# A change to a kernel

A Trainium2 kernel in raw Bass. Each change is traced through the code before it is run; then its result is given, and at the end why.

## The inputs

From the reference program:

~~~python
D_MODEL = 1024
BATCH = 1
SEQ = 256
DEPTH = 1
D_CONV = D_MODEL
CONV_WIDTH = 3
N_HEADS = 16
HEAD_DIM = 64
D_ATTN = N_HEADS * HEAD_DIM
ATTN_PATTERNS = ((128, 1), (512, 4), (2048, 16))
QB = 128
IN_COLS = 4 * D_CONV + 4 * D_ATTN + 2 * D_MODEL
EPS = 1e-6
DEPTH_2 = 2
N_MEM = 256
MAIN_W = 3 * D_MODEL // 4
N_HEADS_2 = MAIN_W // HEAD_DIM
MEM_HEADS = 4
MEM_W = D_MODEL - MAIN_W
MEM_HEAD_DIM = MEM_W // MEM_HEADS
MIX_W = MAIN_W + MEM_W
NSA_KV_HEADS = 1
NSA_KV_W = NSA_KV_HEADS * HEAD_DIM
CMP_LEN = 32
CMP_STRIDE = 16
CMP_HIDDEN = 4 * HEAD_DIM
SLC_BLOCK = 64
SLC_TOPK = 16
WINDOW = 512
NSA_Q_CHUNK = 64
FORCE_SCORE = 1.0e4
MOBA_BLOCK = 256
MOBA_TOPK = 3
MOBA_Q_CHUNK = 8
REL_BUCKETS = 32
REL_MAX_DIST = 128
D_FF = 2816
CONV_W = 3
N_A = DEPTH_2 // 2
N_B = DEPTH_2 - N_A
ALPHA = (2.0 * DEPTH_2) ** 0.25
BETA = (8.0 * DEPTH_2) ** -0.25
LN_EPS = 1e-5
NEG_INF = -1e30
TINY = 1e-30
A_IN = sum(A_IN_SIZES)
B_IN_SIZES = (MAIN_W, MEM_W)
B_IN = sum(B_IN_SIZES)
def setup_inputs(seed=0):
    out = dict(first_inputs(seed))
    for name, value in second_inputs(seed + 1).items():
        if name != "x":
            out[name + "_2"] = value
    return out
def setup_inputs(seed=0):
    import zlib
    import numpy as np
    out = dict(_drawn_inputs(seed))
    spreads = {}
    factors = {'norm_g': 3.77,
     'b_merge': 8.0,
     'final_g': 2.834,
     'a_cmp_pe_k_2': 8.0,
     'a_cmp_w1_k_2': 3.04,
     'a_cmp_w2_k_2': 3.168,
     'a_cmp_pe_v_2': 5.93,
     'a_w_mem_kv_2': 2.859,
     'b_w_mem_kv_2': 2.878,
     'ffn_conv_b_2': 8.0}
    for name, (base, spread) in spreads.items():
        noise = np.random.default_rng([zlib.crc32(name.encode()), seed]).standard_normal(out[name].shape)
        drawn = base * np.exp(spread * noise) if base else spread * noise
        out[name] = jnp.asarray(drawn.astype(out[name].dtype))
    for name, factor in factors.items():
        out[name] = (out[name] * factor).astype(out[name].dtype)
    return out
~~~

## The kernel

This version passes the check below. Parts that the changes do not touch are left out, as marked.

~~~python
from contextlib import ExitStack
import numpy as np
import concourse.bass as bass
from concourse import mybir
F32 = mybir.dt.float32
F32R = mybir.dt.float32r
BF16 = mybir.dt.bfloat16
ALU = mybir.AluOpType
ACT = mybir.ActivationFunctionType
AX = mybir.AxisListType
P = 128
T = 256
NT = T // P
D = 1024
KT = D // P
DH = 64
PAIRS1 = 8
PAIRS2 = 6
NCMP = 15
# ... lines 20 to 29 left out
CAUSAL = P + T
# ... lines 31 to 49 left out
PAIR_BANK = (5, 6, 4, 5, 6, 7, 6, 6, 6, 6)
# ... lines 51 to 54 left out
WARM_PAIR = 6
# ... lines 56 to 58 left out
def pair_at(n):
    return B_CMP + 3 * n + 2 if n < CMP_BLOCKS // 2 else B_CMP + CMP_BLOCKS + n
def slot_of(b):
    return b % RING
class Chain:
    def __init__(self, engine, sem, per=0):
        self.engine, self.sem, self.per, self.n, self.i = engine, sem, per, 0, 0
# ... lines 66 to 73 left out
def build_program(nc, a):
    ctx = ExitStack()
    with ctx:
# ... lines 77 to 80 left out
        bank = [ctx.enter_context(nc.psum_tensor(f"bank{n}", [P, 512], F32)) for n in range(4)]
# ... lines 82 to 98 left out
        oh, ol = mixh[:, 0], mixl[:, 0]
# ... lines 100 to 109 left out
        v_s = sb("v_s", [P, NT, P])
        ks2 = sb("ks2", [P, CMP + T])
        kw2 = sb("kw2", [P, T])
        vc = sb("vc", [48, DH])
# ... lines 114 to 119 left out
        w2 = sb("w2", [P, 2, 2, DH])
# ... lines 121 to 123 left out
        pt = sb("pt", [P, 2, 2, 512])
        scc = sb("scc", [P, 2, NT, 16])
        prc = [sb(f"prc{n}", [P, NT, 2, 32]) for n in range(2)]
        ptc = sb("ptc", [48, T])
# ... lines 128 to 131 left out
        rg = sb("rg", [P, 12])
# ... lines 133 to 145 left out
        xf = pt[:, :, :, :].rearrange("p b a (s t) -> p (b a s) t", s=2)
        blk = pt[:, 0, 0, :].rearrange("p (s l n) -> p s l n", s=2, l=16)
# ... lines 148 to 150 left out
        prs = [pr, memf[:, :, :].rearrange("p (b h s) t -> p b h (s t)", b=2, h=2)]
# ... lines 152 to 164 left out
        S = {}
        norms = ["n0", "n1", "n2", "n3", "n4", "n5"]
        per_norm = {"sum": 2, "mean": 2, "var": 2, "rstd": 2, "z": 4, "x": 2, "half": 1, "off": 2,
                    "turned": KT, "xf": 6, "xf_act": 2, "xh": KT, "xl": KT}
# ... lines 169 to 174 left out
        def turned_x(nm, k):
            bk = bank[{"n0": (0, 1, 2, 3), "n3": (0, 1, 2, 4)}.get(nm, (4, 5, 6, 7))[k // 2]]
            return bk[:, (k % 2) * T:(k % 2 + 1) * T]
# ... lines 178 to 180 left out
        for ph in ("p1", "p3", "p5", "pm3", "pm5"):
            for what in ("s", "max", "exp", "prob", "turned", "pt_act", "pt_dve", "o", "oh", "ol"):
# ... lines 183 to 186 left out
        for what in ("xc", "tz", "yc", "yc_h", "ta", "ya", "ya_h"):
            S["p1", what] = sem(f"p1_{what}")
        for ph in ("p2", "f0", "f1"):
            for what in ("free_a", "m", "mh", "ml", "base", "g"):
                S[ph, what] = sem(f"{ph}_{what}")
# ... lines 192 to 198 stand in the diff
            return slice(0, P) if t == 0 else slice(P, CAUSAL)
        @block.sync
        def _(sp):
            def load(b, slot):
                sp.dma_start(raw[slot][:, :, :], a["stream"][bass.ds(b, 1)].rearrange(
# ... lines 204 to 207 left out
            for b in range(RING):
                load(b, slot_of(b))
# ... lines 210 to 220 left out
            for b in range(N_BLOCKS // RING * RING, N_BLOCKS):
                sp.wait_ge(split_l, b - RING + 1)
                load(b, slot_of(b))
# ... lines 224 to 228 left out
        def _(pool):
# ... lines 230 to 232 left out
            pool.affine_select(out=ident[:, :], in_=ident[:, :], compare_op=ALU.not_equal, fill=1.0,
# ... lines 234 to 236 left out
            def rstd(nm, t, eps):
                norm_wait(pool, nm, "var", t + 1)
                chain.link(pool.tensor_scalar(st[:, 8 + t:9 + t], st[:, 6 + t:7 + t], 1.0 / D, eps,
                                              ALU.mult, ALU.add))
# ... lines 241 to 255 left out
            def pick_values(i):
                if not isinstance(i, int) or i:
                    pool.wait_ge(S["p1", "o"], i)
                pool.tensor_copy(v_s[:, :, :], v_all[:, :, bass.ds(i * P, P)]).then_inc(v_pair, 1)
# ... lines 260 to 272 left out
            def skewed_rows(i):
                return bass.AP(rel_rows.tensor, 2 * i * RELW + 1, [[1, P], [RELW, 2], [1, BIASW]])
            pool.wait_ge(S["p1", "max"], 4 * PAIRS1)
            relative("p3", 0, 12)
            for t in range(NT):
                rstd("n1", t, EPS_RMS)
# ... lines 279 to 290 stand in the diff
                        c = 8 + 2 * h + t
                        p = prc[i % 2][:, t, h, 0:NCMP]
                        pool.tensor_scalar(p, p, rg[:, c:c + 1], None, ALU.mult).then_inc(S["p3", "prob_pool"], 1)
            norm_wait(pool, "n1", "x", 2)
            load_gb(a["ln1_g_2"][0], a["ln1_b_2"][0])
            for nm, g, b, row in (("n2", "ln2_g_2", "ln2_b_2", 0),
# ... lines 297 to 309 left out
        def _(act):
# ... lines 311 to 314 left out
            def refill(i, b, per=RING):
# ... lines 316 to 318 left out
                make_high(slot_of(b), i * (per // RING) + ((b + RING) // RING + 1))
# ... lines 320 to 327 left out
            def norm_high(nm, g, b):
                shift = [0.0 if b is None else gbt[:, b, k:k + 1] for k in range(KT)]
                for k in range(KT):
                    norm_wait(act, nm, "turned", k // 2 * 2 + 2)
# ... lines 332 to 338 left out
            def exps(ph, branch, h, causal=True, to=pr):
                for t in range(NT):
                    c = branch * 4 + h * 2 + t
                    cols = s384(t) if causal else slice(t * T, (t + 1) * T)
# ... lines 343 to 363 left out
            def first(i):
# ... lines 365 to 385 left out
                act.wait_ge(S["p1", "turned"], i * 2 + 1)
                act.activation(pt[:, 0, 0, 0:CAUSAL], bank[5][:, 0:CAUSAL], ACT.Copy
# ... lines 388 to 445 left out
            def pt_evac(ph, want, dst, src):
                act.wait_ge(S[ph, "turned"], want)
                act.activation(dst, src, ACT.Copy).then_inc(S[ph, "pt_act"], 1)
# ... lines 449 to 456 left out
            def finish(ph, r0):
                if ph == "pm3":
                    pt_evac(ph, 1, pt[:, 0, 0, :], bank[2][:, :])
                refill(0, r0)
                refill(0, r0 + 1)
                if ph != "pm3":
                    pt_evac(ph, 1, pt[:, 0, 0, :], bank[2][:, :])
# ... lines 464 to 468 left out
                pt_evac(ph, 3, pt[:, 0, 0, :], bank[2][:, :])
# ... lines 470 to 476 left out
            act.activation(ks2[0:DH, CMP:], bank[1][0:DH, 0:T], ACT.Copy).then_inc(S["p3", "free_act"], 1)
            act.activation(ks2[DH:P, CMP:], bank[1][0:DH, 0:T], ACT.Copy).then_inc(S["p3", "free_act"], 1)
            act.activation(kw2[0:DH, :], bank[1][DH:P, 0:T], ACT.Copy).then_inc(S["p3", "free_act"], 1)
            act.activation(kw2[DH:P, :], bank[1][DH:P, 0:T], ACT.Copy).then_inc(S["p3", "free_act"], 1)
# ... lines 481 to 487 left out
            def queries(i):
                n = QUERY_BLOCK[i]
                act.wait_ge(used, pair_at(n) + 1)
                act.activation(qall[:, i, :], bank[PAIR_BANK[n]][:, 0:T], ACT.Copy, scale=-0.125
                               ).then_inc(S["p3", "q"], 1)
                refill(0, pair_at(n))
            for n in range(4):
# ... lines 495 to 498 left out
                else:
                    refill(0, pair_at(n))
# ... lines 501 to 503 left out
            refill(0, pair_at(4))
            act.wait_ge(S["p3", "w2"], 1)
            act.activation(ks2[0:DH, 0:CMP], bank[3][0:DH, 128:144], ACT.Copy).then_inc(S["p3", "cmp"], 1)
            act.activation(ks2[DH:P, 0:CMP], bank[3][0:DH, 128:144], ACT.Copy).then_inc(S["p3", "cmp"], 1)
# ... lines 508 to 510 left out
            def branch_exps(i, br, heads=(0, 1)):
                for h in heads:
                    act.wait_ge(S["p3", "max"], i * 12 + (br * 4 + 2 * h + 2))
                    exps("p3", br, h, to=prs[i % 2])
            def compressed_exps(i):
# ... lines 516 to 518 left out
                for h in range(2):
                    for t in range(NT):
                        c = 8 + 2 * h + t
                        act.activation(prc[i % 2][:, t, h, 0:NCMP], scc[:, h, t, 0:NCMP], ACT.Exp,
                                       bias=mx[:, c:c + 1], scale=-1.0, accum_out=den[:, c:c + 1]
                                       ).then_inc(S["p3", "exp"], 1)
            branch_exps(0, 0)
            branch_exps(0, 1)
            compressed_exps(0)
# ... lines 528 to 544 stand in the diff
                else:
                    memory_exps("pm3", 0)
                if i + 4 < PAIRS2:
                    queries(i + 4)
                elif i < 4:
                    refill(0, pair_at(6 + i))
# ... lines 551 to 608 left out
            def moba(i):
# ... lines 610 to 616 left out
                if i:
                    pt_evac("p5", 2 * i - 1, pt[:, 0, 0, 0:CAUSAL], bank[5][:, 0:CAUSAL])
# ... lines 619 to 633 left out
            pt_evac("p5", 2 * PAIRS2 - 1, pt[:, 0, 0, 0:CAUSAL], bank[5][:, 0:CAUSAL])
# ... lines 635 to 644 left out
        def _(dve):
# ... lines 646 to 650 left out
            def refill(i, b, per=RING):
                if isinstance(i, int) and b + per * i + RING >= N_BLOCKS:
                    return
                make_low(slot_of(b), i * per + (b + RING + 1))
            def low(dst, src, high, s):
                dve.tensor_tensor(dst, src, high, ALU.subtract).then_inc(s, 1)
            def norm_x(nm, g, b, between=None):
                def fetch(k):
                    if nm in ("n0", "n3") or k < 4:
                        norm_wait(dve, nm, "xh", k // 2 * 2 + 2)
                    else:
                        norm_wait(dve, nm, "turned", k // 2 * 2 + 2)
                    ps = turned_x(nm, k)
                    if b is None:
                        dve.tensor_scalar(xf[:, k, :], ps, gbt[:, g, k:k + 1], None, ALU.mult
                                          ).then_inc(S[nm, "xf"], 1)
                    else:
                        dve.tensor_scalar(xf[:, k, :], ps, gbt[:, g, k:k + 1], gbt[:, b, k:k + 1],
                                          ALU.mult, ALU.add).then_inc(S[nm, "xf"], 1)
# ... lines 670 to 692 left out
            def norm_sum(nm, last_block, alpha, centred, x_from, fill=(), soon=None):
                fill = list(fill)
                if x_from:
                    norm_wait(dve, x_from, "x", 2)
                for t in range(NT):
# ... lines 698 to 704 left out
                    if centred:
                        chain.link(ins)
                        dve.tensor_scalar(st[:, 4 + t:5 + t], st[:, t:t + 1], -1.0 / D, None,
                                          ALU.mult).then_inc(S[nm, "mean"], 1)
# ... lines 709 to 712 left out
                if nm == "n5":
# ... lines 714 to 719 left out
                    for t in range(NT):
                        norm_wait(dve, nm, "off", t + 1)
                        norm_wait(dve, nm, "rstd", t + 1)
                        dve.scalar_tensor_tensor(out=x_tok[:, t, :], in0=x_tok[:, t, :],
                                                 scalar=st[:, 10 + t:11 + t], in1=gb[:, 1, :],
                                                 op0=ALU.mult, op1=ALU.add).then_inc(S[nm, "z"], 2)
                    return
                for t in range(NT):
                    norm_wait(dve, nm, "rstd", t + 1)
                    norm_wait(dve, nm, "mean" if centred else "sum", t + 1)
                    for n in range(2):
                        part = z[:, t, n * 512:(n + 1) * 512]
                        if centred:
                            dve.tensor_scalar(part, part, st[:, 4 + t:5 + t], st[:, 10 + t:11 + t],
                                              ALU.add, ALU.mult).then_inc(S[nm, "z"], 1)
                        else:
                            dve.tensor_scalar(part, part, st[:, 10 + t:11 + t], None,
                                              ALU.mult).then_inc(S[nm, "z"], 1)
# ... lines 738 to 763 left out
            def scale_probs(ph, branch, h, factor, causal=True, p=pr):
                for t in range(NT):
                    c = branch * 4 + h * 2 + t
                    cols = s384(t) if causal else slice(t * T, (t + 1) * T)
                    dve.tensor_scalar(p[:, branch, h, cols], p[:, branch, h, cols],
                                      factor[:, c:c + 1], None, ALU.mult).then_inc(S[ph, "prob"], 1)
# ... lines 770 to 778 left out
            for t in range(NT):
                norm_wait(dve, "n0", "rstd", t + 1)
                for n in range(2):
                    part = slice(n * 512, (n + 1) * 512)
                    dve.tensor_scalar(z[:, t, part], x_tok[:, t, part], st[:, 10 + t:11 + t], None,
                                      ALU.mult).then_inc(S["n0", "z"], 1)
# ... lines 785 to 796 left out
            def first(i):
# ... lines 798 to 830 left out
                dve.wait_ge(S["p1", "turned"], i * 2 + 2)
                dve.tensor_copy(pt[:, 0, 1, 0:CAUSAL], bank[6][:, 0:CAUSAL]).then_inc(S["p1", "pt_dve"], 1)
                dve.wait_ge(S["p1", "free_dve"], i * 4 + 7)
                dve.wait_ge(S["p1", "tz"], i + 1)
                dve.scalar_tensor_tensor(out=t_f[:, :], in0=t_c[:, :], scalar=1.0, in1=bank[2][:, 0:T],
                                         op0=ALU.add, op1=ALU.mult).then_inc(S["p1", "free_dve"], 1)
                dve.wait_ge(S["p1", "free_dve"], i * 4 + 8)
                dve.scalar_tensor_tensor(out=t_e[:, :], in0=t_f[:, :], scalar=0.5, in1=t_b[:, :],
                                         op0=ALU.mult, op1=ALU.mult).then_inc(S["p1", "yc"], 1)
# ... lines 840 to 842 left out
                dve.scalar_tensor_tensor(out=t_f[:, :], in0=t_d[:, :], scalar=1.0, in1=bank[0][:, 0:T],
                                         op0=ALU.add, op1=ALU.mult).then_inc(S["p1", "free_dve"], 1)
# ... lines 845 to 850 left out
                dve.scalar_tensor_tensor(out=t_g[:, :], in0=bank[7][:, 0:T], scalar=0.5, in1=t_f[:, :],
                                         op0=ALU.mult, op1=ALU.mult).then_inc(S["p1", "ya"], 1)
# ... lines 853 to 879 left out
            def part_low(i, c):
                dve.wait_ge(S["p2", "mh"], i + 1)
                dve.scalar_tensor_tensor(out=ml[:, c, :], in0=t_c[:, :], scalar=0.5, in1=mh[:, c, :].bitcast(F32),
                                         op0=ALU.mult, op1=ALU.subtract).then_inc(S["p2", "ml"], 1)
# ... lines 884 to 902 left out
            norm_sum("n1", B_KM0 - 1, 1.0, False, None, fill=[B_KM0 - 1, B_KM0], soon=B_KM0 - 2)
# ... lines 904 to 911 left out
            def memory_probs(ph, j):
                dve.wait_ge(S[ph, "exp"], 4 * j + 4)
                chain.link(dve.reciprocal(rden[:, 0:4], den[:, 0:4]))
                for h in range(2):
                    scale_probs(ph, 0, h, rden, causal=False)
            def finish(ph, r0):
                def transposed(j):
                    dve.wait_ge(S[ph, "turned"], 2 * j + 2)
                    dve.tensor_copy(pt[:, 0, 1, :], bank[3][:, :]).then_inc(S[ph, "pt_dve"], 1)
# ... lines 921 to 951 left out
            for s in range(2):
                for par in range(2):
                    src = bank[0][s * DH:(s + 1) * DH, 0:T].rearrange("p (n l) -> p l n", l=16)
                    for lo in range(2):
                        dst = blk[par * DH:(par + 1) * DH, s, 8 * lo:8 * lo + 8, 0:NCMP]
                        taps = pe_kv[par * DH:(par + 1) * DH, s, 8 * lo:8 * lo + 8].unsqueeze(2)
                        ins = dve.tensor_tensor(dst, src[:, par:16:2, lo:lo + NCMP],
                                                taps.to_broadcast([DH, 8, NCMP]), ALU.add)
                        if (s, par, lo) != (1, 1, 1):
                            ins.then_inc(S["p3", "parts"], 1)
# ... lines 962 to 971 left out
            dve.tensor_copy(v_s[:, :, :], vg[:, :, 0:P]).then_inc(S["p3", "free_dve"], 1)
            dve.wait_ge(S["p3", "free_act"], 5)
            dve.tensor_scalar(g_nsa[:, :, :], t_c[:, 72:144].rearrange("p (t g) -> p t g", t=NT), 0.5, 0.5,
                              ALU.mult, ALU.add).then_inc(S["p3", "gate"], 1)
            refill(0, b + 3)
            def filler(i):
                n = FILL_BLOCK[i]
                bk = bank[PAIR_BANK[n]]
                dve.wait_ge(used, pair_at(n) + 1)
                if i < 2:
                    dve.tensor_scalar(qall[:, PAIRS2 + i, :], bk[:, 0:T], -0.125, None, ALU.mult
                                      ).then_inc(S["p3", "fill"], 1)
                elif i == 3:
                    dve.tensor_copy(vm[:, :, :], bk[:, :].rearrange("p (t c) -> p t c", t=NT)
                                    ).then_inc(S["p3", "fill"], 1)
                refill(0, pair_at(n))
            def branch_mins(i):
                dve.wait_ge(S["p3", "bias_in"], i * 16 + 16)
                for br in range(2):
                    for h in range(2):
                        dve.wait_ge(S["p3", "s"], i * 4 + (2 * br + h + 1))
                        score_min("p3", br, h, bank[2 * br + h], NO_KEY, CMP if br == 0 else 0)
                for h in range(2):
                    for t in range(NT):
                        c = 8 + 2 * h + t
                        first_key = (P if t == 0 else 0) + CMP_LEN - 1
                        last_at = BIASW - 1 - (first_key + CMP_STRIDE * (NCMP - 1))
                        dve.tensor_tensor_reduce(
                            scc[:, h, t, 0:NCMP], bank[h][:, (CMP + P) * t:(CMP + P) * t + NCMP],
                            bias[:, h, last_at:BIASW - first_key:CMP_STRIDE][:, ::-1],
                            1.0, NO_KEY, ALU.add, ALU.min, mx[:, c:c + 1]).then_inc(S["p3", "max"], 1)
            def branch_probs(i, n):
                gate = g_nsa[:, :, i * 6:i * 6 + 6].rearrange("p t (h r) -> p r h t", r=3)
                c = slice(4 * n, 4 * n + 4)
                dve.wait_ge(S["p3", "exp"], i * 12 + 4 * n + 4)
                chain.link(dve.tensor_scalar(deng[:, c], den[:, c], TINY, None, ALU.max))
                chain.link(dve.reciprocal(rden[:, c], deng[:, c]))
                if i and n:
                    dve.wait_ge(S["p3", "prob_pool"], 8 * (i - 1) + 4 * n)
# ... lines 1011 to 1020 stand in the diff
                    dve.wait_ge(used, cmp_block(2 * n + 1) + 1)
                    dve.tensor_copy(hid_rows, bank[3][0:16, :]).then_inc(S["p3", "hid_out"], 1)
                refill(0, cmp_block(2 * n + 1))
                if n == FILL_BLOCK[0]:
                    filler(0)
                else:
                    refill(0, pair_at(n))
# ... lines 1028 to 1055 stand in the diff
                elif i < 4:
                    filler(i)
                o_low("p3", i, i, 7)
            for i in range(PAIRS2):
                nsa(i)
            finish("pm3", B_ROWS0)
            norm_sum("n2", B_KM - 1, ALPHA, True, "n1", fill=[B_KM - 1, B_KM], soon=B_KM - 2)
            norm_x("n2", 2, 3)
            refill(0, B_KM + 1)
            def ffn(ph, layer, b0, nm):
                cf = Chain(dve, dchf[layer], 1)
                def taps(i, c):
                    cf.begin(i)
                    dve.wait_ge(S[ph, "base"], i + 1)
                    cf.link(dve.scalar_tensor_tensor(out=t_a[:, 1:T], in0=bank[2 * c][:, 0:T - 1],
                                                     scalar=convf[:, layer, bass.ds(i, 1), 1], in1=t_a[:, 1:T],
                                                     op0=ALU.mult, op1=ALU.add))
                    dve.scalar_tensor_tensor(out=t_a[:, 2:T], in0=bank[2 * c][:, 0:T - 2],
                                             scalar=convf[:, layer, bass.ds(i, 1), 0], in1=t_a[:, 2:T],
                                             op0=ALU.mult, op1=ALU.add).then_inc(S[ph, "free_a"], 1)
                    cf.end()
                def gated(i, b, c):
                    dve.wait_ge(used, b)
                    dve.wait_ge(S[ph, "g"], i + 1)
                    dve.tensor_tensor(t_c[:, :], bank[2 * c + 1][:, 0:T], t_b[:, :], ALU.mult
# ... lines 1081 to 1106 left out
            norm_sum("n3", B_VM - 1, ALPHA, True, "n2", fill=[B_VM - 1, B_VM], soon=B_VM - 2)
# ... lines 1108 to 1116 left out
            def moba(i):
                b = B_QK + 2 * i
                refill(0, b)
                if i:
                    dve.wait_ge(S["p5", "turned"], 2 * i)
                    dve.tensor_copy(pt[:, 0, 1, 0:CAUSAL], bank[6][:, 0:CAUSAL]).then_inc(S["p5", "pt_dve"], 1)
# ... lines 1123 to 1129 left out
                for h in range(2):
                    scale_probs("p5", 0, h, rden)
# ... lines 1132 to 1137 left out
            dve.wait_ge(S["p5", "turned"], 2 * PAIRS2)
            dve.tensor_copy(pt[:, 0, 1, 0:CAUSAL], bank[6][:, 0:CAUSAL]).then_inc(S["p5", "pt_dve"], 1)
# ... lines 1140 to 1150 left out
        def _(pe):
            def stationary(slot, out, mov_h, mov_l, k0=0, k1=KT, split=0):
                for k in range(k0, k1):
                    if split and k == 0:
                        pe.matmul(out[:, 0:split], wh[slot][:, k, :], mov_h(k)[:, 0:split], start=True, stop=False)
                        pe.matmul(out[:, split:T], wh[slot][:, k, :], mov_h(k)[:, split:T], start=False, stop=False)
                    else:
                        pe.matmul(out, wh[slot][:, k, :], mov_h(k), start=k == 0, stop=False)
                    pe.matmul(out, wh[slot][:, k, :], mov_l(k), start=False, stop=False)
                    last = pe.matmul(out, wl[slot][:, k, :], mov_h(k), start=False, stop=k == KT - 1)
                if k1 == KT:
                    last.then_inc(used, 1)
            def two_stationary(b, nm):
                ready(b + 2)
                for k in range(KT):
                    norm_wait(pe, nm, "xh", k + 1)
                    for n in range(2):
                        out, s = bank[n][:, 0:T], slot_of(b + n)
                        pe.matmul(out, wh[s][:, k, :], xh[:, k, :], start=k == 0, stop=False)
                        pe.matmul(out, wl[s][:, k, :], xh[:, k, :], start=False, stop=False)
                for k in range(KT):
                    x_ready(nm)(k)
                    for n in range(2):
                        last = pe.matmul(bank[n][:, 0:T], wh[slot_of(b + n)][:, k, :], xl[:, k, :],
# ... lines 1175 to 1224 left out
            def last_rows(b, first, second, half, first_made=(), second_made=()):
# ... lines 1226 to 1232 left out
                row_tile(slot_of(b + 1), *second, 0, False, True).then_inc(half, 1)
                row_tile(slot_of(b), *first, 1, False, False).then_inc(used, 1)
                row_tile(slot_of(b + 1), *second, 1, False, True).then_inc(used, 1)
            def ready(b):
                pe.wait_ge(split_l, b)
            def xm(k):
                return xh[:, k, :]
            def xml(k):
                return xl[:, k, :]
            def turn_x(nm, t):
                for k in range(KT):
# ... lines 1244 to 1246 left out
                    if t == NT - 1:
                        ins.then_inc(S[nm, "turned"], 1)
# ... lines 1249 to 1257 left out
            def turn_p(out, p, s):
                for c in range(3):
                    last = pe.transpose(out[:, c * P:(c + 1) * P], p[:, c * P:(c + 1) * P], ident[:, :])
                if s is not None:
                    last.then_inc(s, 1)
            def pv(h, v, p, start, stop):
                r = slice(h * DH, (h + 1) * DH)
                pe.matmul(bank[7][r, 0:T], v(0), p[:, 0:T], start=start, stop=False)
                return pe.matmul(bank[7][r, P:T], v(1), p[:, T:CAUSAL], start=False, stop=stop)
            def values(i, h):
                return lambda t: v_both[:, t, i * P + h * DH:i * P + (h + 1) * DH]
            def warm_up(count, bk=bank[3]):
                for _ in range(count):
                    pe.matmul(bk[:, :], zeros[:, 0:P], zeros[:, :], start=True, stop=True)
            pe.wait_ge(set_up, 5)
            warm_up(WARM_SETUP)
# ... lines 1274 to 1276 left out
            for k in range(KT):
                ready(k + 1)
                x_rows("n0", slot_of(k), [(k, 0, t, n) for t in range(NT) for n in range(2)],
# ... lines 1280 to 1284 left out
            def first(i):
# ... lines 1286 to 1288 left out
                for p, (kind, free, per, count) in enumerate(plan):
                    ready(i * PER1 + (B_FIRST + p + 1))
                    pe.wait_ge(free, i * per + count)
                    stationary(slot_of(B_FIRST + p), bank[p % 3][:, 0:T], xm, xml, split=P if kind == "ga" else 0)
# ... lines 1293 to 1297 left out
                    if kind == "zc":
                        for h in range(2):
                            pe.wait_ge(S["p1", "prob"], i * 4 + (2 * h + 2))
                            turn_p(bank[5 + h], pr[:, 0, h, :], S["p1", "turned"])
                    if kind == "gc":
                        pe.wait_ge(S["p1", "pt_act"], i + 1)
                        pe.wait_ge(S["p1", "pt_dve"], i + 1)
                        pe.wait_ge(v_pair, i + 1)
                        pv(0, lambda t: v_s[:, t, 0:DH], pt[:, 0, 0, :], True, True)
                        pv(1, lambda t: v_s[:, t, DH:P], pt[:, 0, 1, :], True, True).then_inc(S["p1", "o"], 1)
# ... lines 1308 to 1310 left out
            def mix(which, slot, bk, split=0):
                stationary(slot, bk[:, 0:T], lambda k: mixh[:, which, k, :], lambda k: mixl[:, which, k, :],
                           split=split)
            def batches(ph, b0, count, column, half):
# ... lines 1315 to 1317 left out
                def row_made(b, i, c, start=False):
                    ready(b)
                    pe.wait_ge(S[ph, "ml"], i + 1)
                    row(slot_of(b0 + (4 if start else 4 - c)), mh[:, c, :], ml[:, c, :], start, False)
                def four(j):
                    for n in range(4):
                        ready(j * 6 + (b0 + n))
                        column_free(j * 2, n)
                        column(n, slot_of(b0 - 1 + n), SPLIT if n == 0 else 0)
# ... lines 1327 to 1336 left out
            for n, made in enumerate((((dch1, 6 * PAIRS1 - 1), (p1d, 4 * PAIRS1 + 5)),
# ... lines 1338 to 1342 left out
                mix(n % 2, slot_of(B_MIX + n), bank[n])
            batches("p2", B_MIX, KT, lambda n, slot, split: mix(n % 2, slot, bank[n], split), S["n1", "half"])
            def memory_keys(b, nm):
                def keys(n, k0=0, k1=KT):
                    ready(b + n + 1)
                    stationary(slot_of(b + n), bank[2 + n][:, 0:T], lambda k: memh[:, k, :], lambda k: meml[:, k, :],
# ... lines 1349 to 1360 left out
            for n in range(2):
                ready(b + n + 3)
                wide(slot_of(b + n + 2), n, bank[2], xh, xl)
            pe.wait_ge(S["p3", "blkl"], 1)
            def compress(n):
# ... lines 1366 to 1368 left out
                sl = slot_of(cmp_block(n))
# ... lines 1370 to 1375 left out
                    last = pe.matmul(out, blkl[:, s, l2, :], hw, start=False, stop=l2 == 15)
                last.then_inc(used, 1)
            def pair_block(n):
                ready(pair_at(n) + 1)
                bk = bank[PAIR_BANK[n]]
# ... lines 1381 to 1387 stand in the diff
                if n == 3:
                    pe.wait_ge(S["p3", "q"], 1)
                pair_block(n)
            pe.wait_ge(S["p3", "hid_out"], 1)
            for s in range(2):
# ... lines 1393 to 1400 left out
            for hf in range(2):
                pe.matmul(bank[3][0:DH, 128:144], w2[:, 0, hf, :], hid[:, 0, hf, :],
# ... lines 1403 to 1407 left out
            warm_up(WARM_SCORES, bank[7])
# ... lines 1409 to 1411 left out
            def pair_scores(i):
                q = qall[:, i, :]
                pe.wait_ge(S["p3", "q"], i + 1)
                if i:
                    pe.wait_ge(S["p3", "max"], 12 * i)
                for br, keys in enumerate((ks2, kw2)):
# ... lines 1418 to 1428 stand in the diff
            def memory_scores(ph, j):
                for t in range(NT):
                    for h in range(2):
                        r = slice(h * DH, (h + 1) * DH)
                        last = pe.matmul(bank[h][:, t * T:(t + 1) * T],
# ... lines 1434 to 1437 left out
            def nsa(i):
                if i + 1 < PAIRS2:
                    pair_scores(i + 1)
                else:
                    pe.wait_ge(S["p3", "max"], 12 * PAIRS2)
                    pe.wait_ge(S["p3", "fill"], 1)
                    memory_scores("pm3", 0)
                pair_turn(i, 0)
                if i == 0:
                    pe.wait_ge(S["p3", "fill"], 2)
                elif i < 3:
                    pe.wait_ge(S["p3", "q"], i + 4)
                if i < 4:
                    pair_block(6 + i)
                else:
                    pe.wait_ge(S["p3", "fill"], 3)
# ... lines 1454 to 1473 stand in the diff
                for h in range(2):
                    r = slice(32 * h, 32 * h + NCMP)
                    last = pe.matmul(bank[7][h * DH:(h + 1) * DH, 0:T], vc[r, :], ptc[r, :], start=False, stop=True)
                last.then_inc(S["p3", "o"], 1)
            for i in range(PAIRS2):
                nsa(i)
            def memory_turn(ph, j):
                for h in range(2):
# ... lines 1482 to 1486 left out
                    last.then_inc(S[ph, "turned"], 1)
            def memory_out(ph, j):
                for h in range(2):
                    pe.wait_ge(S[ph, "pt_act"], j + 1)
                    if h == 1:
                        pe.wait_ge(S[ph, "pt_dve"], j + 1)
                    for kk in range(NT):
                        last = pe.matmul(bank[2][h * DH:(h + 1) * DH, 0:T],
                                         vm[:, kk, j * P + h * DH:j * P + (h + 1) * DH],
                                         pt[:, 0, h, kk * T:(kk + 1) * T], start=kk == 0, stop=kk == 1)
                last.then_inc(S[ph, "o"], 1)
            def finish(ph, main, r0, half):
                def rows(*ks):
                    for k in ks:
                        ready(r0 + k + 1)
                        row(slot_of(r0 + k), oh[:, k, :], ol[:, k, :], k == 0, False,
                            (S[main, "ol"], PAIRS2) if k == 0 else None)
                if ph == "pm3":
                    warm_up(WARM_PAIR, bank[6])
# ... lines 1506 to 1513 left out
                pe.wait_ge(S[ph, "ol"], 1)
# ... lines 1515 to 1517 left out
                last_rows(r0 + 6, (oh[:, 6, :], ol[:, 6, :]), (oh[:, 7, :], ol[:, 7, :]), half, (), ((S[ph, "ol"], 2),))
            pe.wait_ge(S["p3", "fill"], 3)
            finish("pm3", "p3", B_ROWS0, S["n2", "half"])
            memory_keys(B_KM, "n2")
            def ffn(ph, b0, nm):
                two_stationary(b0, nm)
                pe.wait_ge(kv_free, 4)
                for n in range(2, 4):
                    ready(b0 + n + 1)
                    stationary(slot_of(b0 + n), bank[n][:, 0:T], xm, xml)
                batches(ph, b0, FT, lambda n, slot, split: stationary(slot, bank[n][:, 0:T], xm, xml, split=split),
# ... lines 1529 to 1531 left out
            wide(slot_of(B_VM), 0, bank[3], memh, meml)
            ready(B_VM + 2)
            norm_wait(pe, "n3", "mean", 1)
            for t in range(NT):
                turn_x("n3", t)
                wide(slot_of(B_VM + 1), 1, bank[3], memh, meml, (t,))
            for n in range(4):
                b = B_MOBA + n
                ready(b + 1)
                x_rows("n3", slot_of(b), [(2 * n + j, j, t, 0) for j in range(2) for t in range(NT)],
                       lambda t, n: bank[5 + t])
            for n in range(2):
                b = B_MOBA + 4 + n
                ready(b + 1)
                wide(slot_of(b), n, bank[7], xh, xl)
            fa, fd = S["p5", "free_act"], S["p5", "free_dve"]
            def moba_turn(i):
                for h in range(2):
                    pe.wait_ge(S["p5", "prob"], i * 4 + (2 * h + 2))
                    turn_p(bank[5 + h], pr[:, 0, h, :], S["p5", "turned"])
            def moba_out(i):
                pe.wait_ge(S["p5", "pt_act"], i + 1)
                pe.wait_ge(S["p5", "pt_dve"], i + 1)
                if i:
                    pe.wait_ge(S["p5", "ol"], i)
                for h in range(2):
                    last = pv(h, values(i, h), pt[:, 0, h, :], True, True)
                last.then_inc(S["p5", "o"], 1)
            def moba(i):
                b = B_QK + 2 * i
                for n in range(2):
# ... lines 1563 to 1565 left out
                    stationary(slot_of(b + n), bank[n][:, 0:T], xm, xml)
# ... lines 1567 to 1578 left out
            for n in range(2):
                ready(b + n + 1)
                stationary(slot_of(b + n), bank[n][:, 0:T], xm, xml)
# ... lines 1582 to 1586 left out
            warm_up(WARM_SETUP)
# ... lines 1588 to 1594 left out
def _stream(v):
# ... lines 1596 to 1635 left out
    fill = [_columns(aw, qm), _columns(aw, qm + P)] + wide(kv_a[:, T:2 * T])
# ... lines 1637 to 1639 left out
        add(fill[FILL_BLOCK.index(n)] if n in FILL_BLOCK else _columns(aw, QUERY_BLOCK.index(n) * P))
# ... lines 1641 to 1725 left out
~~~

## The check

Each version is built for the chip and then run in the instruction-level simulator with its race detector on. The run must end, and the outputs must be finite and agree with the reference within bounds. A version can fail by a data race, a semaphore race, a deadlock, NaN or inf, wrong values, a read of memory that it has not written, or a refusal by the build. The simulator fills memory that was never written with NaN and refuses most reads of bytes that still belong to an earlier tile. The race detector takes semaphore waits and drains, with what follows from them, as order. Queue order serves between TensorE's matmuls and transposes, except in the row-tile case below; on another engine it does not order a compute instruction's write after an earlier compute instruction's read, whatever the distance. It also counts as data races, when nothing orders them, two engines on one PSUM bank and 32-partition quadrant, reads included; two matmuls from different row tiles of one tiling mode into one bank and quadrant; and two Pool instructions in which different Q7 cores both read or both write the same 16 partitions, the cores being counted from each operand's start partition. A wait on an engine's compute instruction covers its earlier compute instructions. Most reads of SBUF or PSUM bytes last written under another tensor's name are refused, padding included.

## Change 1, to the kernel above

~~~diff
--- before.py
+++ after.py
@@ -192,7 +192,7 @@
         v_pair, prc_clear = sem("v_pair"), sem("prc_clear")
         v_up = [sem("v1_up"), sem("v2_up")]
         for what in ("blk", "blkh", "blkl", "hid_out", "hid_in", "hid", "w2", "cmp", "q", "gate", "gate_in",
-                     "fill", "parts", "rg", "prob_pool"):
+                     "fill", "parts", "rg", "prob_pool", "prob_last"):
             S["p3", what] = sem(f"p3_{what}")
         block = ctx.enter_context(nc.Block())
         def s384(t):
@@ -279,12 +279,14 @@
             for i in range(PAIRS2):
                 if i + 1 < PAIRS2:
                     relative("p3", i + 1, 12)
-                pool.wait_ge(S["p3", "rg"], 3 * i + 2)
-                for h in range(2):
-                    for t in range(NT):
-                        c = 4 + 2 * h + t
-                        p = prs[i % 2][:, 1, h, s384(t)]
-                        pool.tensor_scalar(p, p, rg[:, c:c + 1], None, ALU.mult).then_inc(S["p3", "prob_pool"], 1)
+                if i < PAIRS2 - 1:
+                    pool.wait_ge(S["p3", "rg"], 3 * i + 2)
+                    for h in range(2):
+                        for t in range(NT):
+                            c = 4 + 2 * h + t
+                            p = prs[i % 2][:, 1, h, s384(t)]
+                            pool.tensor_scalar(p, p, rg[:, c:c + 1], None, ALU.mult
+                                               ).then_inc(S["p3", "prob_pool"], 1)
                 pool.wait_ge(S["p3", "rg"], 3 * i + 3)
                 for h in range(2):
                     for t in range(NT):
@@ -528,17 +530,17 @@
             queries(3)
             act.wait_ge(mem_l, 2)
             def nsa(i):
-                if i == 0:
-                    pt_evac("p3", 1, pt[:, 0, 0, 0:CAUSAL], bank[4][:, 0:CAUSAL])
-                    pt_evac("p3", 2, pt[:, 0, 1, 0:CAUSAL], bank[5][:, 0:CAUSAL])
-                    branch_exps(1, 0)
+                def turned(h):
+                    pt_evac("p3", i * 5 + h + 1, pt[:, 0, h, 0:CAUSAL], bank[4 + h][:, 0:CAUSAL])
+                if i == 0 or i > 3:
+                    for h in range(2):
+                        turned(h)
+                    if i + 1 < PAIRS2:
+                        branch_exps(i + 1, 0)
                 else:
-                    if i + 1 < PAIRS2:
-                        branch_exps(i + 1, 0, (0,))
-                    pt_evac("p3", i * 3 + 1, pt[:, 0, 0, 0:CAUSAL], bank[4][:, 0:CAUSAL])
-                    if i + 1 < PAIRS2:
-                        branch_exps(i + 1, 0, (1,))
-                    pt_evac("p3", i * 3 + 2, pt[:, 0, 1, 0:CAUSAL], bank[5][:, 0:CAUSAL])
+                    for h in range(2):
+                        branch_exps(i + 1, 0, (h,))
+                        turned(h)
                 if i + 1 < PAIRS2:
                     branch_exps(i + 1, 1)
                     compressed_exps(i + 1)
@@ -1011,10 +1013,17 @@
                 dve.tensor_tensor(rg[:, c].rearrange("p (h t) -> p h t", h=2),
                                   rden[:, c].rearrange("p (h t) -> p h t", h=2),
                                   gate[:, (1, 2, 0)[n]], ALU.mult).then_inc(S["p3", "rg"], 1)
-                if n == 0:
+            def selected(i, h):
+                if h == 0:
                     dve.wait_ge(S["p3", "rg"], 3 * i + 1)
-                    for h in range(2):
-                        scale_probs("p3", 0, h, rg, p=prs[i % 2])
+                scale_probs("p3", 0, h, rg, p=prs[i % 2])
+            def windowed(i):
+                dve.wait_ge(S["p3", "rg"], 3 * i + 2)
+                for h in range(2):
+                    for t in range(NT):
+                        c = 4 + 2 * h + t
+                        p = prs[i % 2][:, 1, h, s384(t)]
+                        dve.tensor_scalar(p, p, rg[:, c:c + 1], None, ALU.mult).then_inc(S["p3", "prob_last"], 1)
             for n in range(4):
                 refill(0, cmp_block(2 * n))
                 if n == 3:
@@ -1028,28 +1037,43 @@
             filler(1)
             dve.wait_ge(S["p3", "gate"], 1)
             branch_mins(0)
-            for n in range(3):
+            branch_probs(0, 0)
+            for h in range(2):
+                selected(0, h)
+            for n in (1, 2):
                 branch_probs(0, n)
             def nsa(i):
+                def window_out(h):
+                    dve.wait_ge(S["p3", "turned"], i * 5 + h + 3)
+                    dve.tensor_copy(pt[:, 1, h, 0:CAUSAL], bank[4 + h][:, 0:CAUSAL]
+                                    ).then_inc(S["p3", "pt_dve"], 1)
+                def compressed_out():
+                    dve.wait_ge(S["p3", "turned"], i * 5 + 5)
+                    for t in range(NT):
+                        dve.tensor_copy(ptc[0:32 + NCMP, t * P:(t + 1) * P], bank[4 + t][0:32 + NCMP, CAUSAL:]
+                                        ).then_inc(S["p3", "pt_dve"], 1)
                 if i + 1 < PAIRS2:
                     branch_mins(i + 1)
                     if i == 0:
                         refill(0, pair_at(QUERY_BLOCK[3]))
                     branch_probs(i + 1, 0)
+                    if i < 4:
+                        selected(i + 1, 0)
+                    for h in range(2):
+                        window_out(h)
+                    compressed_out()
+                    if i >= 4:
+                        selected(i + 1, 0)
+                    selected(i + 1, 1)
+                    branch_probs(i + 1, 1)
+                    branch_probs(i + 1, 2)
+                    if i + 1 == PAIRS2 - 1:
+                        windowed(i + 1)
                 else:
                     memory_softmax("pm3", 0)
-                dve.wait_ge(S["p3", "turned"], i * 3 + 3)
-                for h in range(2):
-                    dve.tensor_copy(pt[:, 1, h, 0:CAUSAL], bank[4 + h][:, 0:CAUSAL]
-                                    ).then_inc(S["p3", "pt_dve"], 1)
-                for t in range(NT):
-                    dve.tensor_copy(ptc[0:32 + NCMP, t * P:(t + 1) * P], bank[4 + t][0:32 + NCMP, CAUSAL:]
-                                    ).then_inc(S["p3", "pt_dve"], 1)
-                if i + 1 < PAIRS2:
-                    branch_probs(i + 1, 1)
-                if i + 1 < PAIRS2:
-                    branch_probs(i + 1, 2)
-                else:
+                    for h in range(2):
+                        window_out(h)
+                    compressed_out()
                     memory_probs("pm3", 0)
                 if i + 4 < PAIRS2:
                     refill(0, pair_at(QUERY_BLOCK[i + 4]))
@@ -1381,7 +1405,7 @@
                 if n >= 8:
                     wide(slot_of(pair_at(n)), n - 8, bk, memh, meml)
                 else:
-                    stationary(slot_of(pair_at(n)), bk[:, 0:T], xm, xml)
+                    stationary(slot_of(pair_at(n)), bk[:, 0:T], xm, xml, split=P if n > 4 else 0)
             for n in range(4):
                 compress(2 * n)
                 compress(2 * n + 1)
@@ -1418,11 +1442,13 @@
                     scores(bank[2 * br:2 * br + 2], q, keys, S["p3", "s"], 0 if br else CMP)
             def pair_turn(i, br):
                 for h in range(2):
-                    if br:
+                    if br and i == PAIRS2 - 1:
+                        pe.wait_ge(S["p3", "prob_last"], 2 * h + 2)
+                    elif br:
                         pe.wait_ge(S["p3", "prob_pool"], i * 8 + (2 * h + 2))
                     else:
                         pe.wait_ge(S["p3", "prob"], i * 4 + (2 * h + 2))
-                    turn_p(bank[4 + h], prs[i % 2][:, br, h, :], None if br else S["p3", "turned"])
+                    turn_p(bank[4 + h], prs[i % 2][:, br, h, :], S["p3", "turned"])
             pair_scores(0)
             pe.wait_ge(S["p3", "fill"], 1)
             pair_block(5)
@@ -1454,20 +1480,20 @@
                     warm_up(WARM_PAIR, bank[6])
                 pe.wait_ge(S["p3", "pt_act"], i * 2 + 2)
                 pair_turn(i, 1)
-                pe.wait_ge(S["p3", "prob_pool"], i * 8 + 8)
+                if i == 0:
+                    pe.wait_ge(S["p3", "q"], 4)
+                    warm_up(WARM_PAIR, bank[7])
+                else:
+                    pe.wait_ge(S["p3", "ol"], i)
+                for h in range(2):
+                    pv(h, lambda t: v_s[:, t, 0:DH], pt[:, 0, h, :], True, False)
+                pe.wait_ge(S["p3", "prob_pool"], i * 8 + (8 if i < PAIRS2 - 1 else 4))
+                pe.wait_ge(S["p3", "pt_dve"], i * 4 + 2)
                 for t in range(NT):
                     last = pe.transpose(bank[4 + t][0:32 + NCMP, CAUSAL:],
                                         prc[i % 2][:, t, :, :].rearrange("p h n -> p (h n)")[:, 0:32 + NCMP],
                                         ident[:, :])
                 last.then_inc(S["p3", "turned"], 1)
-                if i == 0:
-                    pe.wait_ge(S["p3", "q"], 4)
-                    warm_up(WARM_PAIR, bank[7])
-                else:
-                    pe.wait_ge(S["p3", "ol"], i)
-                for h in range(2):
-                    pv(h, lambda t: v_s[:, t, 0:DH], pt[:, 0, h, :], True, False)
-                pe.wait_ge(S["p3", "pt_dve"], i * 4 + 2)
                 for h in range(2):
                     pv(h, lambda t: v_s[:, t, DH:P], pt[:, 1, h, :], False, False)
                 pe.wait_ge(S["p3", "pt_dve"], i * 4 + 4)
~~~

### Trace

1. The hunks, in order.
- Semaphores: adds `S["p3", "prob_last"]`.
- Pool loop: skips the windowed scaling of `prs[i % 2][:, 1]` at i = 5, with its wait on `rg` and four increments of `prob_pool`.
- ACT `nsa`: `pt_evac` waits on `turned` at `i * 5 + h + 1`; for i > 3 both evacuations of banks 4 and 5 come before `branch_exps(i + 1, 0)`.
- DVE helpers: `selected` is split out of `branch_probs`; `windowed` is new (`prs`, `rg`, `prob_last`).
- DVE `nsa`: per-head `window_out`, then `compressed_out` (banks 4, 5, `pt`, `ptc`, `pt_dve`); `selected` calls move.
- `pair_block`: `split=P` for n = 5, 6, 7 (banks 7, 6, 6).
- `pair_turn`: increments `turned` for both branches; waits on `prob_last` at i = 5.
- PE `nsa`: the first `pv` pair (bank 7) moves ahead of the compressed transposes; waits on `prob_pool` and `pt_dve` precede them.

2. Count of `turned`. Per trip TensorE now increments: selected h0, h1 (5i+1, 5i+2), windowed h0, h1 (5i+3, 5i+4), compressed (5i+5). ACT waits 5i+1, 5i+2; `window_out` waits 5i+3, 5i+4; `compressed_out` waits 5i+5. Trip 0: 1, 2, 3, 4, 5. Trip 3: 16 to 20. Trip 5: 26 to 30. One engine increments, and the Trainium skill, "TensorE: Matmul & The Clock Gate", states that matmuls complete in program order. Each value names one transpose.

3. Count of `prob_pool`. Trips 0 to 4 give 8 each, total 40. Trip 5 gives only the 4 compressed increments, total 44. TensorE waits `i * 8 + 8` (8, ..., 40) and at i = 5 `40 + 4 = 44`. DVE waits `8 * (i - 1) + 4 * n`, largest at i = 5, n = 2: 40, reached in Pool trip 4. `prob_last` reaches 4 and TensorE waits 2 and 4. `prob` keeps the order h0 (2 increments), h1 (2 increments) per pair, so `i * 4 + 2 * h + 2` still matches. All counts are met.

4. Do two engines meet on banks 4 and 5? `window_out(0)` reads bank 4 after `turned` 5i+3 while TensorE writes bank 5, a different bank. ACT's reads of both banks precede through `pe.wait_ge(S["p3", "pt_act"], i * 2 + 2)`. The compressed transposes write `bank[4 + t][0:47, CAUSAL:]`, and wait `pt_dve >= i * 4 + 2`, which both `window_out` copies supply. `compressed_out` reads after 5i+5, while TensorE writes only bank 7. The next `pair_turn(i + 1, 0)` follows `pe.wait_ge(S["p3", "pt_dve"], i * 4 + 4)`. The sequence is closed at each edge.

5. `pt` and `ptc`. `window_out` of trip i overwrites `pt[:, 1, h]`, read by `pv` in TensorE trip i − 1; `turned` 5i+3 is a later TensorE instruction, so the wait covers those reads. The same holds for `ptc` with 5i+5 and `pt[:, 0, h]` with 5i+1. The moved `pv` reads `pt[:, 0]` after the `pt_act` wait and writes bank 7 after `ol >= i`.

6. Moved reads of `rg`. `selected(j, h)` reads `rg[:, 0:4]`, written by `branch_probs(j, 0)`; `selected(j, 0)` waits `rg >= 3j + 1`, and `selected(j, 1)` always follows it. The next write, `branch_probs(j + 1, 0)`, comes on the same engine, where queue order does not count. It waits `exp >= 12(j+1) + 4`, which follows `max` increments of `branch_mins(j + 1)`, later DVE instructions than both `selected(j, h)`. That wait covers the reads. `windowed(5)` reads `rg[:, 4:8]` after `rg >= 17` and `prs[1][:, 1]` after the `exp >= 68` wait in `branch_probs(5, 1)`. A `tensor_scalar` on SBUF with a pointer scalar has the form of `scale_probs`, legal on VectorE.

7. Does ACT overwrite `prs[(i+1) % 2]` too early? `branch_exps(i + 1, br)` waits on `max` from `branch_mins(i + 1)`, which waits on `s` from `pair_scores(i + 1)` at the start of TensorE trip i. That follows all transposes of trip i − 1, which waited for the scalings of pair i − 1. Ordered.

8. Is there a cycle? Trips 1 to 3: DVE runs `branch_probs(i + 1, 0)`, needing ACT's `branch_exps(i + 1, 0, (1,))`, which follows `turned(0)`, needing `prob >= 4i + 2` from DVE trip i − 1. `window_out(0)` needs `pt_act >= 2i + 2` and `prob_pool >= 8i + 2`, the latter after `rg >= 3i + 2` from DVE trip i − 1. The compressed transposes need `rg >= 3i + 3`, also from trip i − 1, and `pt_dve` from `window_out`. `ol >= i` comes from `o_low` ending DVE trip i − 1. Trip 4: ACT evacuates first, needing `prob >= 20` from DVE trip 3. Trip 5: `prob_last` comes from DVE trip 4, after `branch_probs(5, 2)`. The `q` waits in TensorE trips 1 and 2 (5 and 6) come from ACT trips 0 and 1. `q >= 4` comes before ACT's loop. `branch_exps(i + 1, 1)` and `compressed_exps` wait only for `max`, given at the head of DVE trip i. No wait points forward to its own successor.

9. Pool after the removed block. The wait `rg >= 3i + 2` goes at i = 5; `rg >= 18` remains and guards the compressed scaling. At i = 5 `relative` is not called. Its body is left out, as are `memory_softmax` and `o_low`. DVE trip 5 reads `rden`/`den` in `memory_probs`, whose position after the copies is unchanged; `windowed` touches neither.

10. The split in `pair_block`. At k = 0: a matmul to columns 0:128 with `start=True`, then to 128:256 with `start=False`. The Trainium skill, "PSUM — Partial Sum Buffer", states that the first flag clears the written-bits over the whole bank on the quadrants written, and that a matmul without it overwrites where the bit is clear. The weights have 128 columns, so all four quadrants of bank 7 or 6 are cleared; the second matmul overwrites columns 128:256, and the rest accumulate. No other group is open in that bank: bank 6 holds only the pair block, and block 5 uses bank 7 before trip 0. Operands `xm(0)[:, 0:128]` are slices of the same `xh`.

11. Bank 7 group. `pv(0, ..., True, False)` and `pv(1, ..., True, False)` start on partitions 0–63 and 64–127, different quadrants. The transposes that now sit inside the group write banks 4 and 5, so bank 7's bits stay set for the second `pv` pair and the `vc` matmuls. The `vc` matmuls follow the second `pv` pair as before, on different quadrants per head.

12. Weighing. Counts match on all trips, no cycle appears, and the arithmetic is unchanged. The riskiest new access is the compressed transposes into banks 4 and 5 next to DVE's `window_out` reads, closed by `pe.wait_ge(S["p3", "pt_dve"], i * 4 + 2)`. The remaining doubt lies in lines left out. The version is expected to pass.

Verdict before the run: it passes the check (chance of passing: 84 in 100).

### Result

The version passed the check. It also gave the right result on a Trainium2 chip.

## Why change 1 passed

A near version failed with a data race:

~~~text
PsumBankConflict: PSUM bank conflict (core 0): DVE READ(ysum0) and the earlier PE WRITE(ysum0) both use PSUM bank 4, partitions 0-31, and nothing orders them: the earlier instruction is PE instruction #2923 and engine DVE is only synchronized with PE instructions through #2919.
Prior Instruction I-5038 :  PE Matmult wait:S[p3_prob_pool]>=8 out=[dt.float32@ysum0_set+384:[[1024, 47], [1, 128]]] in=[dt.float32@sb_ident_set:[[128, 128], [1, 128]], dt.float32@sb_prc0_set:[[128, 128], [1, 47]]] start_tensor_calc=True stop_tensor_calc=True is_transpose=True tile_size=(128, 64) tile_position=(0, 0) 
[cut]
~~~

From that version to this one:

~~~diff
--- before.py
+++ after.py
@@ -1481,5 +1481,13 @@
                 pe.wait_ge(S["p3", "pt_act"], i * 2 + 2)
                 pair_turn(i, 1)
+                if i == 0:
+                    pe.wait_ge(S["p3", "q"], 4)
+                    warm_up(WARM_PAIR, bank[7])
+                else:
+                    pe.wait_ge(S["p3", "ol"], i)
+                for h in range(2):
+                    pv(h, lambda t: v_s[:, t, 0:DH], pt[:, 0, h, :], True, False)
                 pe.wait_ge(S["p3", "prob_pool"], i * 8 + (8 if i < PAIRS2 - 1 else 4))
+                pe.wait_ge(S["p3", "pt_dve"], i * 4 + 2)
                 for t in range(NT):
                     last = pe.transpose(bank[4 + t][0:32 + NCMP, CAUSAL:],
@@ -1487,13 +1495,5 @@
                                         ident[:, :])
                 last.then_inc(S["p3", "turned"], 1)
-                if i == 0:
-                    pe.wait_ge(S["p3", "q"], 4)
-                    warm_up(WARM_PAIR, bank[7])
-                else:
-                    pe.wait_ge(S["p3", "ol"], i)
-                for h in range(2):
-                    pv(h, lambda t: v_s[:, t, 0:DH], pt[:, 0, h, :], True, False)
-                for h in range(2):
-                    pe.wait_ge(S["p3", "pt_dve"], i * 4 + h + 1)
+                for h in range(2):
                     pv(h, lambda t: v_s[:, t, DH:P], pt[:, 1, h, :], False, False)
                 pe.wait_ge(S["p3", "pt_dve"], i * 4 + 4)
~~~

The weak point is banks 4 and 5 in TensorE's `nsa`. With `turned` now incremented per head, DVE's `window_out(h)` reads `bank[4 + h][:, 0:CAUSAL]` after `turned >= i * 5 + h + 3`, which comes before the compressed transposes into `bank[4 + t][0:32 + NCMP, CAUSAL:]`. In the original kernel, DVE waited `i * 3 + 3`, a value given after those transposes, so no read could overlap them.

The deciding rule comes from the Trainium skill, "PSUM — Partial Sum Buffer": two engines on one bank and quadrant collide even on disjoint columns. The line that keeps the version right is `pe.wait_ge(S["p3", "pt_dve"], i * 4 + 2)`, placed ahead of the transposes. Both `window_out` copies must complete to reach that value.

The near version waited on `pt_dve` only after the transposes. Its message names I-5038, a transpose from `sb_prc0_set` to offset 384 over 47 partitions of bank 4, waiting only on `p3_prob_pool >= 8`, which is trip 0, t = 0. The DVE read is cut from the message. The code identifies it as `window_out(0)`: it reads bank 4 after `turned >= 3`, DVE is synchronized only through #2919, and the gap up to #2923 matches the three transposes of head 1 into bank 5. The passing version also gave the right result on a chip; no chip run of the near version is shown.

The trace in hindsight. Step 4 decided it: the compressed transposes wait `pt_dve >= i * 4 + 2`, supplied by both `window_out` copies, and step 12 named those transposes as the riskiest new access, closed by that line.

Step 9 rested on left-out lines (`relative`, `memory_softmax`, `o_low`). Step 7 took the increments of `max` and `s` from `score_min` and `scores`, step 6 those of `exp` from `exps`, step 8 assumed that `compressed_exps` waits only for `max`, and step 10 assumed 128 weight columns, none of them printed. The pass settles those doubts for the check.

To carry over. When a PSUM evacuation is moved to wait on an earlier TensorE increment, check every later TensorE write into the same bank and quadrant, other columns included, for a wait that covers that evacuation, placed before the write.
